# A change to a kernel

A Trainium2 kernel in raw Bass. Each change is traced through the code before it is run; then its result is given, and at the end why.

## The inputs

From the reference program:

~~~python
D_MODEL = 1024
BATCH = 1
SEQ = 256
DEPTH = 4
N_MIXERS = 3
EXPAND = 2
D_INNER = EXPAND * D_MODEL
CONF_KERNEL = 31
SHORT_KERNEL = 3
FOX_HEADS = 16
FOX_HEAD_DIM = D_INNER // FOX_HEADS
Q_BLOCK = 128
NORM_EPS = 1e-6
N_A = (DEPTH + 2) // 3
N_B = (DEPTH + 1) // 3
N_C = DEPTH // 3
DEPTH_2 = 1
HEAD_DIM = 64
REL_BUCKETS = 32
REL_MAX_DIST = 2048
A_HEADS = 8
A_IDX_HEADS = 4
A_IDX_DIM = 64
A_TOPK_MAX = 256
B_HEADS = 8
B_KV_HEADS = 2
B_GROUP = B_HEADS // B_KV_HEADS
B_CMP_LEN = 32
B_CMP_STRIDE = 16
B_SEL_LEN = 64
B_SEL_TOPK_MAX = 16
B_WINDOW = 512
B_Q_BLOCK = 64
C_GROUPS = ((128, 1), (512, 4), (2048, 16))
C_HEADS_PER_GROUP = 4
C_HEADS = C_HEADS_PER_GROUP * len(C_GROUPS)
C_PAD = 2048
REL_HEADS = A_HEADS + B_HEADS + C_HEADS
D_FF = ((8 * D_MODEL + 3 * 256 - 1) // (3 * 256)) * 256
IN_TOTAL = sum(IN_SIZES)
_gather_rows = jax.vmap(lambda a, i: a[i])
_drawn_inputs = setup_inputs
def setup_inputs(seed=0):
    out = dict(first_inputs(seed))
    for name, value in second_inputs(seed + 1).items():
        if name != "x":
            out[name + "_2"] = value
    return out
def setup_inputs(seed=0):
    import zlib
    import numpy as np
    out = dict(_drawn_inputs(seed))
    spreads = {}
    factors = {'a_conv_b': 3.17,
     'a_ln_b': 5.69,
     'b_q_norm': 3.242,
     'b_k_norm': 3.532,
     'qk_norm_g_2': 2.785}
    for name, (base, spread) in spreads.items():
        noise = np.random.default_rng([zlib.crc32(name.encode()), seed]).standard_normal(out[name].shape)
        drawn = base * np.exp(spread * noise) if base else spread * noise
        out[name] = jnp.asarray(drawn.astype(out[name].dtype))
    for name, factor in factors.items():
        out[name] = (out[name] * factor).astype(out[name].dtype)
    return out
~~~

## The kernel

This version passes the check below. Parts that the changes do not touch are left out, as marked.

~~~python
from contextlib import ExitStack
import numpy as np
import concourse.bass as bass
from concourse import mybir
F32 = mybir.dt.float32
F32R = mybir.dt.float32r
ALU = mybir.AluOpType
ACT = mybir.ActivationFunctionType
AX = mybir.AxisListType.X
P = 128
S = 256
TB = S // P
D = 1024
KD = D // P
E = 2048
# ... lines 16 to 18 left out
TAPS = 31
TAPS_DVE = 20
TAPS_POOL = TAPS - TAPS_DVE
# ... lines 22 to 27 left out
NCMP = (S - 32) // 16 + 1
# ... lines 29 to 61 left out
    for tb in range(TB):
# ... lines 63 to 66 left out
        for half in range(2):
# ... lines 68 to 78 left out
def program(nc, t, out):
    ctx = ExitStack()
    with ctx:
# ... lines 82 to 88 left out
        def sem(name):
            return ctx.enter_context(nc.semaphore(name))
        cst = sb("cst", C_END)
        ident = cst[:, C_ID:C_ID + P]
# ... lines 93 to 99 left out
        std = sb("std", 2 * S)
        rr = sb("rr", 2 * S)
# ... lines 102 to 129 left out
        convw = sb("convw", 2 * TAPS * KE)
# ... lines 131 to 148 left out
        Lb = scratch[:, 0:6 * 384].rearrange("p (r w) -> p r w", w=384)
        PT = scratch[:, 2304:2304 + 6 * 384].rearrange("p (r w) -> p r w", w=384)
        bank = [ctx.enter_context(nc.psum_tensor(f"bank{i}", [P, 512], F32)) for i in range(8)]
# ... lines 152 to 164 left out
        mstat = small[:, 64:64 + 18].rearrange("p (r n) -> p r n", r=3)
# ... lines 166 to 176 left out
        half_done = sem("half_done")
# ... lines 178 to 208 left out
        def wait(eng, s, value):
            if value > 0:
                eng.wait_ge(s, value)
# ... lines 212 to 216 left out
        def unit_in(w, segments, dve=False, plain=False):
            parts, at = [], 0
# ... lines 219 to 224 left out
        def unit_block(w, nk, c0, dve=True):
# ... lines 226 to 229 left out
        def unit_rows(w, k0, nk, c0, width, per, dve=True):
# ... lines 231 to 257 left out
        def hs(u):
            return range(first_half[u], first_half[u + 1] if u + 1 < len(first_half) else len(halves))
# ... lines 260 to 278 left out
        def split_ready(pe, h):
            pe.wait_ge(hi_done, n_hi[h])
            if halves[h][4]:
                pe.wait_ge(lo_dve, n_dve(h))
            else:
                pe.wait_ge(lo_pool, n_hi[h] - n_dve(h))
        hi_at, dve_at, pool_at = [0], [0], [0]
        def hi_to(act, h_last):
            while hi_at[0] <= min(h_last, len(halves) - 1):
                h = hi_at[0]
                hi_at[0] += 1
                if not is_split(h):
                    continue
                u, src, k, n, _ = halves[h]
                landed(act, u)
                q = n_hi[h] - 1
                if q >= HALVES:
                    act.wait_ge(half_done, splits[q - HALVES] + 1)
                nc.scalar.copy(piece(whi, h)[:, :, 0:n], src).then_inc(hi_done, 1)
# ... lines 298 to 306 left out
        def lo_dve_to(dve, h_last):
            lo_to(dve, nc.vector, dve_at, True, lo_dve, h_last)
        def lo_pool_to(pool, h_last):
            lo_to(pool, nc.gpsimd, pool_at, False, lo_pool, h_last)
        groups = []
# ... lines 312 to 352 left out
        def plan_fox(ph):
# ... lines 354 to 358 left out
            for s, (kind, i) in enumerate(FOX_PAIRS):
                c0 = (3 if kind == "z" else 2) * E + i * 4 * P
# ... lines 361 to 374 left out
        m_rb, m_n, m_mix = sem("m_rb"), sem("m_n"), sem("m_mix")
        m_hi, m_lo, m_ev = sem("m_hi"), sem("m_lo"), sem("m_ev")
        br_used, br_sum, mix_s, mixed = sem("br_used"), sem("br_sum"), sem("mix_s"), sem("mixed")
        oh_done, ol_done, mh_done, ml_done = sem("oh_done"), sem("ol_done"), sem("mh_done"), sem("ml_done")
# ... lines 379 to 582 left out
        def norm_dve_all(dve, ph, ks=range(KD)):
# ... lines 584 to 616 left out
        def proj_T(pe, g, u, first=False, ph=0, at=None, at_k=None, between=None):
# ... lines 618 to 643 left out
        def proj_wide(pe, m, u, first=False, ph=0):
# ... lines 645 to 670 left out
        def proj_N_split(pe, g, u):
            b = take_bank(pe, g)
            for a, h in enumerate(hs(u)):
                split_ready(pe, h)
                wh, wl = piece(whi, h), piece(wlo, h)
                for tb in range(TB):
                    o, ts = b[:, tb * S:(tb + 1) * S], slice(tb * P, (tb + 1) * P)
                    for k in range(4):
                        first, end = a == 0 and k == 0 and tb == 0, a == 1 and k == 3
# ... lines 680 to 688 left out
        def out_unit(pe, n, i, hi, lo, nk, ready, base):
# ... lines 690 to 704 left out
            for a, h in enumerate(hs(u)):
# ... lines 706 to 708 left out
                for k in range(KD):
# ... lines 710 to 712 left out
                    first, end = kk == 0 and a == 0, kk == nk - 1
# ... lines 714 to 717 left out
        def out_pe_ffn(pe, n):
            for d in range(2):
                for k0, u in n["out"][d]:
                    for i, h in enumerate(hs(u)):
                        split_ready(pe, h)
                        wh, wl = piece(whi, h), piece(wlo, h)
                        ks = range(k0 + 2 * i, k0 + 2 * i + 2)
# ... lines 725 to 728 left out
                        for tb in range(TB):
                            o, ts = bank[4 + 2 * d + tb][:, :], slice(tb * P, (tb + 1) * P)
# ... lines 731 to 739 left out
        def act_ahead(act, u):
            hi_to(act, ahead(u))
# ... lines 742 to 818 left out
        def conf_act(act, n):
# ... lines 820 to 846 left out
            for c in range(KE):
                act.wait_ge(u_done, j * KE + c + 1)
                for i in range(TAPS_POOL):
# ... lines 850 to 863 left out
                    bias = cols[:, ROWB + j * KE + c:ROWB + j * KE + c + 1] if i == 0 else 0.0
                    nc.scalar.activation(tmp[:, m % 4, :], src, ACT.Identity, scale=taps[:, j, k, c:c + 1],
                                         bias=bias).then_inc(tmp_done, 1)
# ... lines 867 to 900 left out
        def conf_pool(pool, n):
            j = n["j"]
            lo_pool_to(pool, last(n["vg"][0][1]))
            for c in range(KE):
                first = (j * KE + c) * TAPS_POOL
# ... lines 906 to 929 left out
        def conf_dve(dve, n):
# ... lines 931 to 967 left out
            for gi, cs in enumerate(TILE_GROUPS):
# ... lines 969 to 973 left out
                pair = len(cs) == 2
# ... lines 975 to 1020 left out
            nc.vector.scalar_tensor_tensor(l_var, l_sums[:, :, 1], 1.0 / E, l_msq, ALU.mult, ALU.subtract).then_inc(var_done, 1)
            def diagonal(i, col):
                for tb in range(TB):
                    nc.vector.tensor_scalar(l_diag[i][:, tb * P:(tb + 1) * P], ident, col[:, tb:tb + 1], None, ALU.mult).then_inc(stat_diag, 1)
# ... lines 1025 to 1030 left out
            def centre(q):
                nc.vector.tensor_tensor(yb[:, 2 * q:2 * q + 2, :], yb[:, 2 * q:2 * q + 2, :], both(3), ALU.add).then_inc(dc_done, 1)
# ... lines 1033 to 1037 left out
            for q in range(KE // 2 + 2):
                if q + 2 < KE // 2:
                    centre(q + 2)
                if q < KE // 2:
                    dve.wait_ge(dc_done, j * (KE // 2) + q + 1)
                    nc.vector.tensor_tensor(yb[:, 2 * q:2 * q + 2, :], yb[:, 2 * q:2 * q + 2, :], both(2), ALU.mult).then_inc(dn_done, 1)
# ... lines 1044 to 1050 left out
        def conf_pe(pe, n):
# ... lines 1052 to 1061 left out
            def stats_turned():
                pe.wait_ge(mean_done, j + 1)
                nc.tensor.transpose(bank[7][:, 0:P], x_sums[:, 0:P], ident)
                nc.tensor.transpose(bank[7][:, P:S], x_sums[:, P:S], ident).then_inc(stat_tr, 1)
# ... lines 1066 to 1068 left out
            for c in range(KE):
# ... lines 1070 to 1082 left out
                for q in SUMS.get(c, ()):
                    pair_sums(q)
                if c in Z_BEHIND:
                    i = Z_BEHIND[c]
                    wait(pe, sz_done, j * 8 + i if i else 0)
# ... lines 1088 to 1090 left out
            pe.wait_ge(shift_done, j + 1)
            proj_T(pe, *n["z"][3], at=z_bank(n, 3))
            pe.wait_ge(sz_done, j * 8 + 2)
            proj_T(pe, *n["z"][4], at=z_bank(n, 4), at_k={(1, 1): lambda: pair_sums(6)})
            proj_T(pe, *n["z"][5], at_k={(0, 2): lambda: pair_sums(7), (0, 7): stats_turned, (1, 3): lambda: spread(0), (1, 6): lambda: spread(1)})
            proj_T(pe, *n["z"][6])
# ... lines 1097 to 1104 stand in the diff
                self.bias_laid = sem(f"{name}_bias_laid")
                self.n_laid = [2 * sum(1 for x in jobs[:i] for part in x["parts"] if "lay" in part) for i in range(len(jobs) + 1)]
                self.nm_done = sem(f"{name}_max_ready")
                self.exp_done = sem(f"{name}_exp_done")
                self.norm_done = sem(f"{name}_probs_ready")
                self.tr_done = sem(f"{name}_probs_transposed")
# ... lines 1111 to 1116 stand in the diff
                return bank[self.o_banks[tile % len(self.o_banks)]]
            def summed(self, p):
                if not self.paired or p < 0:
                    return p + 1
                j = max(i for i in range(len(self.jobs)) if self.first[i] <= p)
                j0 = j - self.jobs[j]["half"]
                return self.first[j0] + 2 * (p - self.first[j]) + self.jobs[j]["half"] + 1
        BLOCKS = ((0, P), (P, 3 * P))
        def spans(part):
            return ((0, NCMP), (P, P + NCMP)) if part.get("cmp") else BLOCKS
        def qk_pe(pe, A, j, ready=None):
            job = A.jobs[j]
            for s, v in job.get("waits", []):
                pe.wait_ge(s, v)
            for i, part in enumerate(job["parts"]):
                p = A.first[j] + i
                wait(pe, A.ttr_done, 2 * (p - 1))
                b = bank[2 + p % 2]
                more = part.get("more", [])
                for tb, (c0, c1) in enumerate(spans(part)):
                    mm = nc.tensor.matmul(b[:, c0:c1], part["q"][:, tb * P:(tb + 1) * P], part["k"][:, 0:c1 - c0],
                                          start=(tb == 0), stop=not more, skip_group_check=True)
                for m, (l, r) in enumerate(more):
                    for tb, (c0, c1) in enumerate(spans(part)):
                        mm = nc.tensor.matmul(b[:, c0:c1], l(tb), r(tb), start=False, stop=(m == len(more) - 1), skip_group_check=True)
                mm.then_inc(A.s_ready, 1)
        def lay_dve(dve, A, j):
            for i, part in enumerate(A.jobs[j]["parts"]):
                p = A.first[j] + i
# ... lines 1146 to 1152 stand in the diff
            for i, part in enumerate(job["parts"]):
                p = A.first[j] + i
                dve.wait_ge(A.s_ready, p + 1)
                if "lay" in part:
                    dve.wait_ge(A.bias_laid, A.n_laid[j + 1])
# ... lines 1158 to 1168 stand in the diff
            if job.get("joint"):
# ... lines 1170 to 1175 stand in the diff
            act.wait_ge(A.nm_done, j + 1)
            for i, part in enumerate(job["parts"]):
# ... lines 1178 to 1184 stand in the diff
            r = j % 3
            n = len(job["parts"])
            dve.wait_ge(A.exp_done, 2 * A.first[j + 1])
            s = sstat[:, r, :].rearrange("p (b i) -> p b i", b=2)[:, :, 0:n]
            f = fstat[:, r, :].rearrange("p (b i) -> p b i", b=2)[:, :, 0:n]
            if job.get("joint"):
                chain(dve, nc.vector.tensor_reduce(jstat[:, r, 2:4], s, AX, ALU.add))
                s, f = jstat[:, r, 2:4], fstat[:, r, 0:2]
            chain(dve, nc.vector.tensor_scalar(s, s, 1e-30, None, ALU.max))
            chain(dve, nc.vector.reciprocal(f, s))
            if job.get("gate") is not None:
                chain(dve, nc.vector.tensor_tensor(f, f, job["gate"], ALU.mult))
            for i, part in enumerate(job["parts"]):
# ... lines 1198 to 1219 stand in the diff
                p = A.first[j] + i
                act.wait_ge(A.tr_done, p + 1)
                wait(act, A.pv_done, A.summed(p - 6))
                rows_, w = (NCMP, S) if part.get("cmp") else (P, 3 * P)
                nc.scalar.copy(PT[0:rows_, p % 6, 0:w], A.tr_bank(p)[0:rows_, 0:w]).then_inc(A.pt_copied, 1)
        def pv_pe(pe, A, j):
            job = A.jobs[j]
            tile, half, mw = job["tile"], job["half"], job["width"]
            for s, v in job.get("v_waits", []):
                pe.wait_ge(s, v)
            if half == 0:
                wait(pe, A.o_done, A.o_base + tile - 1 if tile >= 2 else 0)
            o = A.o_bank(tile)[64 * half:64 * half + mw, :]
            n = len(job["parts"])
            for i, part in enumerate(job["parts"]):
                p = A.first[j] + i
                pe.wait_ge(A.pt_copied, p + 1)
                if part.get("cmp"):
# ... lines 1238 to 1241 left out
                mm.then_inc(A.pv_done, 1)
        def pv_pair_pe(pe, A, j):
            pair = A.jobs[j:j + 2]
            tile = pair[0]["tile"]
            for job in pair:
                for s, v in job.get("v_waits", []):
                    pe.wait_ge(s, v)
            wait(pe, A.o_done, A.o_base + tile + 1 - len(A.o_banks))
            n = len(pair[0]["parts"])
            out = [A.o_bank(tile)[64 * a:64 * a + HD, :] for a in range(2)]
            for i in range(n):
                pe.wait_ge(A.pt_copied, A.first[j + 1] + i + 1)
                parts = [job["parts"][i] for job in pair]
                slot = [(A.first[j + a] + i) % 6 for a in range(2)]
                if parts[0].get("cmp"):
                    for a in range(2):
                        nc.tensor.matmul(out[a][:, 0:S], parts[a]["v"](0), PT[0:NCMP, slot[a], 0:S], start=(i == 0), stop=(i == n - 1))\
                            .then_inc(A.pv_done, 1)
                    continue
                for a in range(2):
                    nc.tensor.matmul(out[a][:, 0:S], parts[a]["v"](0), PT[:, slot[a], 0:S], start=(i == 0), stop=False)
                for a in range(2):
                    nc.tensor.matmul(out[a][:, P:S], parts[a]["v"](1), PT[:, slot[a], S:S + P], start=False, stop=(i == n - 1))\
                        .then_inc(A.pv_done, 1)
# ... lines 1266 to 1283 left out
        for h in range(FH):
            part = {"q": qk[:, h, 0, :], "k": qk[:, h, 1, :], "lay": lambda at, tb, h=h: lay_forget(at, tb, h),
                    "v": lambda sblk, h=h: vb[:, sblk, h * P:(h + 1) * P]}
            fox_jobs.append({"parts": [part], "tile": h, "half": 0, "width": P, "waits": [(f_n, 4 * (h // 2) + 4)],
# ... lines 1288 to 1304 left out
        def fox_act(act, n):
# ... lines 1306 to 1308 left out
            def gates_log(act):
                raw_wait(act, n["ph"], 0)
                nc.scalar.activation(fw[:, 0, :], fw[:, 1, :], ACT.Identity, bias=fb).then_inc(f_e, 1)
# ... lines 1312 to 1314 left out
                nc.scalar.activation(fw[:, 1, :], fw[:, 1, :], ACT.Exp, scale=-1.0).then_inc(f_e, 1)
                act.wait_ge(f_e, 3)
                nc.scalar.activation(fw[:, 1, :], fw[:, 1, :], ACT.Ln, bias=1.0).then_inc(f_e, 1)
            def root(stage):
                act.wait_ge(f_ss, 8 * stage + 8)
                nc.scalar.activation(std[:, :], bank[7][:, :], ACT.Sqrt, scale=1.0 / FD, bias=eps).then_inc(f_std, 1)
# ... lines 1321 to 1383 left out
        def fox_dve(dve, n):
# ... lines 1385 to 1390 left out
            def scale(s):
# ... lines 1392 to 1461 left out
        def fox_pe(pe, n):
# ... lines 1463 to 1498 left out
            def v_half(k0, h):
                split_ready(pe, h)
                wh, wl = piece(whi, h), piece(wlo, h)
                for kk in range(2):
                    k = k0 + kk
                    for tb in range(TB):
                        o, ts = bank[tb][:, :], slice(tb * P, (tb + 1) * P)
# ... lines 1506 to 1618 left out
        def short_dve(dve, n):
# ... lines 1620 to 1622 left out
            for c in range(KE):
# ... lines 1624 to 1658 left out
                nc.vector.tensor_tensor(y_slot(dve, n["y0"] + c), src[:, 0:S], cac[:, c % 2, :], ALU.mult).then_inc(y_raw, 1)
# ... lines 1660 to 1675 left out
        SLOTS = {0: (0,), 1: (1,), 2: (2,), 3: (3,), 6: (4,), 7: (5,), 8: (6, 7), 9: (8,), 10: (9,), 11: (10,), 12: (11,), 13: (12,), 14: (13,)}
# ... lines 1677 to 1687 left out
        AQ, BQ, KS, KW, CQ, CK = 2, 4, 6, 7, 8, 11
# ... lines 1689 to 1691 left out
        rest = vb_flat[:, TB * 1116:TB * E]
# ... lines 1693 to 1708 left out
        def q_of(s0, h):
            half = h % 2
# ... lines 1711 to 1715 left out
        jobs = []
        for hh in range(C_SLOTS):
            parts = []
# ... lines 1719 to 1722 left out
            jobs.append({"parts": parts, "joint": True, "tile": hh // 2, "half": hh % 2, "width": HD})
        for h in range(B_H):
            g = h // (B_H // B_G)
            parts = [{"cmp": True, "q": q_of(BQ, h), "k": half_of(kcT, h)[:, g * NCMP:(g + 1) * NCMP],
                      "bias": lambda tb: cst[:, C_CMP + tb * NCMP:C_CMP + (tb + 1) * NCMP],
                      "v": lambda sblk, g=g: vcN[:, g, :]},
                     {"q": q_of(BQ, h), "k": half_of(qk[:, KS, g, :], h), "bias": bias_of(A_H + h),
                      "v": lambda sblk, g=g: vflat[:, sblk, V_S + g * HD:V_S + (g + 1) * HD]},
                     {"q": q_of(BQ, h), "k": half_of(qk[:, KW, g, :], h), "bias": bias_of(A_H + h),
                      "v": lambda sblk, g=g: vflat[:, sblk, V_W + g * HD:V_W + (g + 1) * HD]}]
            jobs.append({"parts": parts, "gate": gate_s[:, :, 3 * h:3 * h + 3], "tile": 2 + h // 2, "half": h % 2, "width": HD})
        for h in range(A_H):
            part = {"q": q_of(AQ, h), "k": half_of(qk[:, 0, 0, :], h), "bias": bias_of(h),
                    "more": [(lambda tb: ident_r, lambda tb: amask[:, 0:P] if tb == 0 else amask[:, P:3 * P])],
                    "v": lambda sblk: vflat[:, sblk, V_A:V_A + HD]}
            jobs.append({"parts": [part], "tile": 6 + h // 2, "half": h % 2, "width": HD})
        NJ = len(jobs)
        jobs[0]["waits"] = [(m_n, NORMED), (T_loaded, 16 * ROWS_APART)]
# ... lines 1741 to 1759 stand in the diff
        def mix_copy(act, n, f, a):
            u = n["mix"][f][1]
            act.wait_ge(half_done, hs(u)[a] + 1)
            nc.scalar.copy(mixt(2 * f)[:, a, :], mix_bank(n, f, a)[:, S:2 * S]).then_inc(mix_copied, 1)
        def mix_add(dve, n, f, a):
            dve.wait_ge(mix_copied, 2 * f + a + 1)
            nc.vector.tensor_tensor(mixt(2 * f)[:, a, :], mix_bank(n, f, a)[:, 0:S], mixt(2 * f)[:, a, :], ALU.add).then_inc(m_mix, 1)
        def o_high(act, j):
            ts = HI_AT.get(j, ())
            if ts:
                act.wait_ge(AM.o_done, ts[-1] + 1)
                y0 = Y_AT[ts[0]]
                nc.scalar.copy(y_hi[:, y0:y0 + len(ts), :], oT[:, ts[0]:ts[-1] + 1, :]).then_inc(oh_done, 1)
        def o_low(dve, j):
            ts = LO_AT.get(j, ())
            if ts:
                dve.wait_ge(oh_done, list(LO_AT).index(j) + 1)
# ... lines 1777 to 1797 stand in the diff
                for odd in range(2):
                    own = (SEL + 1 - odd) // 2
                    pairs = c_sel[:, 32 * odd:32 * odd + 2 * own].bitcast(F32).rearrange("p (g a) -> p g a", a=2).unsqueeze(3).to_broadcast((P, own, 2, HD))
                    to = sel.rearrange("p (g a e) -> p g a e", a=2, e=HD)[:, odd:SEL:2, :, :]
                    nc.scalar.copy(to, pairs).then_inc(m_hi, 1)
            def index_relu(i):
                for m in range(2 * (i - 5), 2 * (i - 4)):
                    act.wait_ge(i_s, m + 1)
                    wait(act, i_a, m - 3)
# ... lines 1807 to 1809 left out
            def square_heads(src):
                q = count[0]
                wait(act, m_ss, q - 3)
                nc.scalar.activation(msq[q % 4], src, ACT.Square).then_inc(m_sq, 1)
                count[0] += 1
            for i, (kind, g, u) in enumerate(n["in"]):
# ... lines 1816 to 1825 left out
                if kind == "raw":
                    slot = qk[:, SLOTS[i][0], :, :].rearrange("p a t -> p (a t)")
# ... lines 1828 to 1833 left out
                    elif i >= 4:
                        nc.scalar.copy(slot, b[:, :]).then_inc(m_raw, 1)
# ... lines 1836 to 1872 left out
                if i == 15:
                    act.wait_ge(m_ss, NORMED)
                    nc.scalar.activation(std[:, :], bank[7][:, :], ACT.Sqrt, scale=1.0 / HD, bias=eps).then_inc(m_std, 1)
                    nc.scalar.activation(kstd, bank[4][:, 64:94], ACT.Sqrt, scale=1.0 / HD, bias=eps).then_inc(m_std, 1)
                if i == 16:
                    act.wait_ge(m_rr, 1)
                    for at, part in zip(mrr, (m_rows, m_low)):
                        nc.scalar.copy(at[part, :], rr[part, :]).then_inc(m_hi, 1)
                if i == 10:
                    for g2 in range(2):
                        act.wait_ge(k_mm, 5)
                        nc.scalar.copy(vcN[:, g2, :], bank[5][0:NCMP, 64 + 64 * g2:128 + 64 * g2]).then_inc(k_v, 1)
            for f in range(BEFORE):
# ... lines 1886 to 1904 stand in the diff
            for p, (h, _, _, _) in enumerate(n["br"]):
                hi_to(act, h + 3)
                if p < 6:
# ... lines 1908 to 1914 stand in the diff
            out_act(act, n)
        def br_bank(p):
            return bank[(2, 3, 0, 1, 4, 5, 6, 7, 2, 3, 0, 1)[p]]
        def mix_high(act, d2):
            act.wait_ge(mixed, d2 + 1)
# ... lines 1920 to 1924 left out
        def mixers_dve(dve, n):
            rms_dve(dve, n["ph"])
            lo_dve_to(dve, last(n["in"][1][2]))
            for i in range(4):
# ... lines 1929 to 1940 left out
                nc.vector.tensor_tensor(qk[:, SLOTS[i][0], :, :], bank[g % 2][:, :].rearrange("p (a t) -> p a t", t=S),
                                        rr_both(), ALU.mult).then_inc(m_ev, 1)
# ... lines 1943 to 1958 left out
            for m in range(8):
# ... lines 1960 to 1965 left out
                if h == 0:
                    nc.vector.tensor_scalar(at, rel4[:, m % 4, 0:w], vflat[:, tb, V_IW:V_IW + 1], None, ALU.mult).then_inc(i_a, 1)
                else:
                    nc.vector.scalar_tensor_tensor(at, rel4[:, m % 4, 0:w], vflat[:, tb, V_IW + h:V_IW + h + 1], at,
                                                   ALU.mult, ALU.add).then_inc(i_a, 1)
            dve.wait_ge(i_a, 8)
            for tb in range(TB):
                at = isc[:, 0:P] if tb == 0 else isc[:, P:3 * P]
                mk = cst[:, C_MASK + P:C_MASK + S] if tb == 0 else cst[:, C_MASK:C_MASK + S]
                nc.vector.tensor_tensor(at, at, mk, ALU.add).then_inc(i_a, 1)
# ... lines 1976 to 1978 left out
            for r in range(TOPK // 8):
                for tb in range(TB):
                    at = isc[:, 0:P] if tb == 0 else isc[:, P:3 * P]
                    wait(dve, i_top, done[tb])
# ... lines 1983 to 1985 left out
                for tb in range(TB):
                    at = isc[:, 0:P] if tb == 0 else isc[:, P:3 * P]
                    wait(dve, i_top, done[tb])
                    nc.vector.match_replace(at, best[:, tb, :], at, -3.0e38).then_inc(i_top, 1)
# ... lines 1990 to 1992 left out
            for tb in range(TB):
                at = slice(0, P) if tb == 0 else slice(P, 3 * P)
                nc.vector.tensor_scalar(amask[:, at], isc[:, at], -2.0e38, NEG, ALU.is_gt, ALU.mult).then_inc(i_m, 1)
            nc.vector.tensor_copy(ident_r, ident).then_inc(i_m, 1)
            dve.wait_ge(m_std, 1)
            nc.vector.reciprocal(rr[:, :], std[:, :]).then_inc(m_rr, 1)
# ... lines 1999 to 2001 left out
            nc.vector.scalar_tensor_tensor(kcT, kraw, cols[:, QK2 + 3:QK2 + 4], kstd, ALU.mult, ALU.mult).then_inc(k_fin, 1)
            for i, (at, part, other) in enumerate(zip(mrr, (m_rows, m_low), (m_low, m_rows))):
                dve.wait_ge(m_hi, 3 + i)
                nc.vector.tensor_tensor(at[other, :], rr[part, :], at[part, :].bitcast(F32), ALU.subtract).then_inc(m_lo, 1)
            gain = {0: cols[:, QK2 + 1:QK2 + 2], AQ: gq[:, 1:2], BQ: gq[:, 2:3], KS: cols[:, QK2 + 3:QK2 + 4],
                    CQ: gq[:, 3:4], CK: cols[:, QK2 + 5:QK2 + 6]}
            def scale(m, q, b):
# ... lines 2009 to 2013 left out
                nc.vector.scalar_tensor_tensor(flat, flat, gcol, b[:, 0:wd], ALU.mult, ALU.mult).then_inc(m_n, 1)
            order_q = EARLY + LATE
            for at in SPREAD:
                for m in SPREAD[at]:
                    scale(m, order_q[m], bank[2 + m % 4])
                if at >= NU:
                    lo_dve_to(dve, hs(n["mix"][1][1])[at - NU])
                    mix_add(dve, n, 0, at - NU)
                elif at == NU - 2:
                    lo_dve_to(dve, last(n["mix"][0][1]))
# ... lines 2024 to 2050 stand in the diff
                dve.wait_ge(mix_s, p + 1)
                gt = mixt(2 * p)
                nc.vector.tensor_tensor(gt, gt, br_bank(p)[:, :].rearrange("p (a t) -> p a t", t=S), ALU.mult).then_inc(br_used, 1)
                dve.wait_ge(br_used, p + 1)
                if 4 <= p < 8:
                    nc.vector.tensor_tensor(gt, gt, mixt(2 * (p - 4)), ALU.add).then_inc(br_sum, 1)
                if p >= 8:
                    dve.wait_ge(br_sum, p - 7)
                    nc.vector.tensor_tensor(gt, gt, mixt(2 * (p - 4)), ALU.add).then_inc(mixed, 1)
# ... lines 2060 to 2063 left out
        def bass_view(ap):
            got = []
            for g in range(B_G):
                a = ap[:, g, 0:S]
                got.append(bass.AP(tensor=a.tensor, offset=a.offset, ap=[list(a.ap[0]), [16, NCMP], [2, LC]]))
            return got
        def mixers_pe(pe, n):
            def sums(q):
                pe.wait_ge(m_sq, q + 1)
                c0 = C_E2 + 30 - 2 * (q // 4)
                nc.tensor.matmul(bank[7][32 * (q % 4):32 * (q % 4) + 32, :], cst[:, c0:c0 + 32], msq[q % 4],
                                 start=(q < 4), stop=(q >= NORMED - 4)).then_inc(m_ss, 1)
            def spreads(i):
                for m in SPREAD.get(i, ()):
# ... lines 2078 to 2080 left out
                    wait(pe, m_n, m - 3)
# ... lines 2082 to 2086 left out
            for i, (kind, g, u) in enumerate(n["in"]):
# ... lines 2088 to 2107 left out
                if 4 <= i < 8:
                    if i == 4:
                        pe.wait_ge(m_ev, 2)
                    for m in range(2 * (i - 4), 2 * (i - 3)):
                        tb, h = divmod(m, IDX_H)
                        wait(pe, i_r, m - 1)
                        half = h % 2
# ... lines 2115 to 2128 left out
                if i == 9:
# ... lines 2130 to 2132 left out
                    for g2 in range(B_G):
                        nc.tensor.transpose(bank[5][0:NCMP, 64 + 64 * g2:128 + 64 * g2], vcT[0:64, g2 * NCMP:(g2 + 1) * NCMP],
                                            ident[0:64, 0:64]).then_inc(k_mm, 1)
            while pend:
                sums(pend.pop(0))
            for f in range(BEFORE):
                for a in range(2):
                    mix_half(pe, n, f, a)
                    spreads(NU + 2 * f + a)
            def branch(p):
                h, c, ends, tiles = n["br"][p]
                b = br_bank(p)
                if p < 2:
                    pe.wait_ge(AM.ttr_done, 2 * NP)
                elif p < 4:
                    pe.wait_ge(m_mix, 24)
                elif p < 6 or p == 7:
                    pe.wait_ge(AM.pt_copied, NP)
                elif p == 6:
# ... lines 2152 to 2158 stand in the diff
                    cs = slice(c + a * P, c + (a + 1) * P)
                    mm = products(b[:, a * S:(a + 1) * S], [((wh[:, k, cs], wl[:, k, cs]), (y_hi[:, y, :], h_lo[:, l, :]))
# ... lines 2161 to 2179 stand in the diff
        NAT_AT_GU = (8, 10, 12, 14)
        h_copied, h_added = sem("h_copied"), sem("h_added")
        def ffn_act(act, n):
            rms_act(act, n["ph"])
            for i, (g, u) in enumerate(n["gu"]):
                if i == 2:
                    for r in range(4):
                        norm_high(act, n["ph"], r, u)
                act_ahead(act, u)
# ... lines 2189 to 2200 left out
                wait(act, y_raw, n["y0"] + i - 1 if i >= 2 else 0)
# ... lines 2202 to 2208 left out
        def ffn_dve(dve, n):
            rms_dve(dve, n["ph"])
            for i, (g, u) in enumerate(n["gu"]):
# ... lines 2212 to 2226 left out
                nc.vector.tensor_tensor(y_slot(dve, n["y0"] + i), src[:, S:2 * S], sg[:, i % 2, :], ALU.mult).then_inc(y_raw, 1)
# ... lines 2228 to 2360 left out
~~~

## The check

Each version is built for the chip and then run in the instruction-level simulator with its race detector on. The run must end, and the outputs must be finite and agree with the reference within bounds. A version can fail by a data race, a semaphore race, a deadlock, NaN or inf, wrong values, a read of memory that it has not written, or a refusal by the build. The simulator fills memory that was never written with NaN and refuses most reads of bytes that still belong to an earlier tile. The race detector takes semaphore waits and drains, with what follows from them, as order. Queue order serves between TensorE's matmuls and transposes, except in the row-tile case below; on another engine it does not order a compute instruction's write after an earlier compute instruction's read, whatever the distance. It also counts as data races, when nothing orders them, two engines on one PSUM bank and 32-partition quadrant, reads included; two matmuls from different row tiles of one tiling mode into one bank and quadrant; and two Pool instructions in which different Q7 cores both read or both write the same 16 partitions, the cores being counted from each operand's start partition. A wait on an engine's compute instruction covers its earlier compute instructions. Most reads of SBUF or PSUM bytes last written under another tensor's name are refused, padding included.

## Change 1, to the kernel above

~~~diff
--- before.py
+++ after.py
@@ -1097,8 +1097,9 @@
             proj_T(pe, *n["z"][7])
             out_pe(pe, n, y_hi, y_lo, KE, y_split, n["y0"])
         class Jobs:
-            def __init__(self, name, jobs, o_done, o_base=0, tr_banks=(4, 5), o_banks=(6, 7), paired=False):
+            def __init__(self, name, jobs, o_done, o_base=0, tr_banks=(4, 5), o_banks=(6, 7), paired=False, slots=None):
                 self.jobs, self.tr_banks, self.o_banks, self.paired = jobs, tr_banks, o_banks, paired
+                self.slots = slots or [Lb[:, i, :] for i in range(6)]
                 self.first = [sum(len(x["parts"]) for x in jobs[:i]) for i in range(len(jobs) + 1)]
                 self.s_ready = sem(f"{name}_logits_ready")
                 self.ttr_done = sem(f"{name}_bias_added")
@@ -1111,6 +1112,8 @@
                 self.pt_copied = sem(f"{name}_transposes_copied")
                 self.pv_done = sem(f"{name}_values_summed")
                 self.o_done, self.o_base = o_done, o_base
+            def slot(self, p):
+                return self.slots[p % len(self.slots)]
             def tr_bank(self, p):
                 return bank[self.tr_banks[p % len(self.tr_banks)]]
             def o_bank(self, tile):
@@ -1146,7 +1149,7 @@
                 if "lay" in part:
                     wait(dve, A.tr_done, p - 5)
                     for tb, (c0, c1) in enumerate(BLOCKS):
-                        part["lay"](Lb[:, p % 6, c0:c1], tb).then_inc(A.bias_laid, 1)
+                        part["lay"](A.slot(p)[:, c0:c1], tb).then_inc(A.bias_laid, 1)
         def scores_dve(dve, A, j):
             job = A.jobs[j]
             r = j % 3
@@ -1158,11 +1161,15 @@
                 else:
                     wait(dve, A.tr_done, p - 5)
                 for tb, (c0, c1) in enumerate(spans(part)):
-                    bias = Lb[:, p % 6, c0:c1] if "lay" in part else part["bias"](tb)
-                    nc.vector.tensor_tensor_reduce(Lb[:, p % 6, c0:c1], bank[2 + p % 2][:, c0:c1], bias, 1.0,
+                    bias = A.slot(p)[:, c0:c1] if "lay" in part else part["bias"](tb)
+                    nc.vector.tensor_tensor_reduce(A.slot(p)[:, c0:c1], bank[2 + p % 2][:, c0:c1], bias, 1.0,
                                                    -3.0e38, ALU.add, ALU.max, mstat[:, r, 3 * tb + i:3 * tb + i + 1])\
                         .then_inc(A.ttr_done, 1)
             dve.wait_ge(A.ttr_done, 2 * A.first[j + 1])
+            max_dve(dve, A, j)
+        def max_dve(dve, A, j):
+            job = A.jobs[j]
+            r = j % 3
             n = len(job["parts"])
             m = mstat[:, r, :].rearrange("p (b i) -> p b i", b=2)[:, :, 0:n]
             d = nstat[:, r, :].rearrange("p (b i) -> p b i", b=2)[:, :, 0:n]
@@ -1170,6 +1177,44 @@
                 chain(dve, nc.vector.tensor_reduce(jstat[:, r, 0:2], m, AX, ALU.max))
                 m, d = jstat[:, r, 0:2], nstat[:, r, 0:2]
             nc.vector.tensor_scalar(d, m, -1.0, 1e29, ALU.mult, ALU.min).then_inc(A.nm_done, 1)
+        def qk_pair_pe(pe, A, J, i):
+            pair = A.jobs[2 * J:2 * J + 2]
+            if i == 0:
+                for job in pair:
+                    for s, v in job.get("waits", []):
+                        pe.wait_ge(s, v)
+            wait(pe, A.ttr_done, 2 * (A.first[2 * J] + 2 * i))
+            parts = [job["parts"][i] for job in pair]
+            more = parts[0].get("more", [])
+            for tb in range(TB):
+                for a, part in enumerate(parts):
+                    c0, c1 = spans(part)[tb]
+                    mm = nc.tensor.matmul(bank[2 + a][:, c0:c1], part["q"][:, tb * P:(tb + 1) * P], part["k"][:, 0:c1 - c0],
+                                          start=(tb == 0), stop=not more, skip_group_check=True)
+                    if tb and not more:
+                        mm.then_inc(A.s_ready, 1)
+            for m in range(len(more)):
+                for a, part in enumerate(parts):
+                    l, r = part["more"][m]
+                    for tb, (c0, c1) in enumerate(spans(part)):
+                        mm = nc.tensor.matmul(bank[2 + a][:, c0:c1], l(tb), r(tb), start=False, stop=(m == len(more) - 1), skip_group_check=True)
+                    if m == len(more) - 1:
+                        mm.then_inc(A.s_ready, 1)
+        def scores_pair_dve(dve, A, J, i):
+            dve.wait_ge(A.s_ready, A.first[2 * J] + 2 * i + 2)
+            for a in range(2):
+                j = 2 * J + a
+                part = A.jobs[j]["parts"][i]
+                p = A.first[j] + i
+                wait(dve, A.tr_done, p + 1 - len(A.slots))
+                for tb, (c0, c1) in enumerate(spans(part)):
+                    nc.vector.tensor_tensor_reduce(A.slot(p)[:, c0:c1], bank[2 + a][:, c0:c1], part["bias"](tb), 1.0,
+                                                   -3.0e38, ALU.add, ALU.max, mstat[:, j % 3, 3 * tb + i:3 * tb + i + 1])\
+                        .then_inc(A.ttr_done, 1)
+        def max_pair_dve(dve, A, J):
+            dve.wait_ge(A.ttr_done, 2 * A.first[2 * J + 2])
+            for j in (2 * J, 2 * J + 1):
+                max_dve(dve, A, j)
         def exps_act(act, A, j):
             job = A.jobs[j]
             r = j % 3
@@ -1178,7 +1223,7 @@
                 p = A.first[j] + i
                 for tb, (c0, c1) in enumerate(spans(part)):
                     nm = nstat[:, r, tb:tb + 1] if job.get("joint") else nstat[:, r, 3 * tb + i:3 * tb + i + 1]
-                    nc.scalar.activation(Lb[:, p % 6, c0:c1], Lb[:, p % 6, c0:c1], ACT.Exp, bias=nm, scale=1.0,
+                    nc.scalar.activation(A.slot(p)[:, c0:c1], A.slot(p)[:, c0:c1], ACT.Exp, bias=nm, scale=1.0,
                                          accum_out=sstat[:, r, 3 * tb + i:3 * tb + i + 1]).then_inc(A.exp_done, 1)
         def norm_dve(dve, A, j):
             job = A.jobs[j]
@@ -1198,22 +1243,20 @@
                 p = A.first[j] + i
                 for tb, (c0, c1) in enumerate(spans(part)):
                     fac = fstat[:, r, tb:tb + 1] if job.get("joint") else fstat[:, r, 3 * tb + i:3 * tb + i + 1]
-                    nc.vector.tensor_scalar(Lb[:, p % 6, c0:c1], Lb[:, p % 6, c0:c1], fac, None, ALU.mult)\
+                    nc.vector.tensor_scalar(A.slot(p)[:, c0:c1], A.slot(p)[:, c0:c1], fac, None, ALU.mult)\
                         .then_inc(A.norm_done, 1)
-        def tr_pe(pe, A, j, which=(0, 1, 2)):
+        def tr_pe(pe, A, j):
             for i, part in enumerate(A.jobs[j]["parts"]):
-                if i not in which:
-                    continue
                 p = A.first[j] + i
                 pe.wait_ge(A.norm_done, 2 * p + 2)
                 wait(pe, A.pt_copied, p + 1 - len(A.tr_banks))
                 b = A.tr_bank(p)
                 if part.get("cmp"):
                     for tb in range(TB):
-                        mm = nc.tensor.transpose(b[0:NCMP, tb * P:(tb + 1) * P], Lb[:, p % 6, tb * P:tb * P + NCMP], ident)
+                        mm = nc.tensor.transpose(b[0:NCMP, tb * P:(tb + 1) * P], A.slot(p)[:, tb * P:tb * P + NCMP], ident)
                 else:
                     for m in range(3):
-                        mm = nc.tensor.transpose(b[:, m * P:(m + 1) * P], Lb[:, p % 6, m * P:(m + 1) * P], ident)
+                        mm = nc.tensor.transpose(b[:, m * P:(m + 1) * P], A.slot(p)[:, m * P:(m + 1) * P], ident)
                 mm.then_inc(A.tr_done, 1)
         def pt_act(act, A, j):
             for i, part in enumerate(A.jobs[j]["parts"]):
@@ -1741,19 +1784,18 @@
         jobs[C_SLOTS]["waits"] = [(k_fin, 1)]
         jobs[C_SLOTS]["v_waits"] = [(k_v, 3)]
         jobs[C_SLOTS + B_H]["waits"] = [(i_m, 3)]
-        AM = Jobs("m", jobs, sem("m_output_used"), tr_banks=(4, 5, 7), o_banks=(6,), paired=True)
+        AM = Jobs("m", jobs, sem("m_output_used"), tr_banks=(4, 5, 7), o_banks=(6,), paired=True,
+                  slots=[Lb[:, i, :] for i in range(6)] + [rest[:, 384 * i:384 * (i + 1)] for i in range(3)]
+                  + [std[:, 0:384], rr[:, 0:384], convw[:, 512:896]])
+        NPAIR = NJ // 2
         BEFORE = 2
-        SHARE = [1] * NJ
         SPREAD = {NU - 2: range(0, 4), NU - 1: range(4, 8), NU: range(8, 12), NU + 1: range(12, NORMED)}
-        HI_AT = {13: (0, 1), 14: (2, 3), 15: (4, 5), 16: (6,), 18: (7,), 20: (8,), 21: (9,)}
-        LO_AT = {14: (0, 1), 15: (2, 3), 16: (4, 5), 17: (6,), 19: (7,), 21: (8,), 22: (9,)}
+        HI_AT = {6: (0, 1), 7: (2, 3), 8: (4, 5), 9: (6, 7), 10: (8,), 11: (9,)}
+        LO_AT = {J + 1: ts for J, ts in HI_AT.items()}
         Y_AT = [8, 9, 10, 11, 12, 13, 14, 15, 0, 1]
         L_AT = [12, 13, 14, 15, 20, 21, 8, 9, 10, 11]
         NP = sum(len(x["parts"]) for x in jobs)
-        assert 2 * BEFORE + sum(SHARE) == 24 and len(SHARE) == NJ
-        def filler_at(j):
-            m = 2 * BEFORE + sum(SHARE[:j])
-            return [divmod(i, 2) for i in range(m, m + SHARE[j])]
+        assert BEFORE + NPAIR == 12
         mix_copied = sem("mix_copied")
         def mix_bank(n, f, a):
             return bank[(n["mix"][0][0] + 2 * f + a) % 2]
@@ -1777,21 +1819,23 @@
                 y0, l0 = Y_AT[ts[0]], L_AT[ts[0]]
                 nc.vector.tensor_tensor(h_lo[:, l0:l0 + len(ts), :], oT[:, ts[0]:ts[-1] + 1, :],
                                         y_hi[:, y0:y0 + len(ts), :].bitcast(F32), ALU.subtract).then_inc(ol_done, 1)
-        def mix_half(pe, n, f, a):
+        def mix_half(pe, n, f, a, ks=range(KD)):
             g, u = n["mix"][0][0], n["mix"][f][1]
             b = mix_bank(n, f, a)
-            if f == 0:
-                wait(pe, *groups[g - 2 + a])
-            else:
-                pe.wait_ge(m_mix, 2 * f + a - 1)
             h = hs(u)[a]
-            split_ready(pe, h)
+            if ks[0] == 0:
+                if f == 0:
+                    wait(pe, *groups[g - 2 + a])
+                else:
+                    pe.wait_ge(m_mix, 2 * f + a - 1)
+                split_ready(pe, h)
             wh, wl = piece(whi, h), piece(wlo, h)
-            for k in range(KD):
+            for k in ks:
                 nc.tensor.matmul(b[:, :], wh[:, k, :], xhl[:, k, :, :].rearrange("p s t -> p (s t)"), start=(k == 0), stop=False,
                                  skip_group_check=True)
                 mm = nc.tensor.matmul(b[:, 0:S], wl[:, k, :], xh[:, k, :], start=False, stop=(k == KD - 1), skip_group_check=True)
-            mm.then_inc(half_done, 1)
+            if ks[-1] == KD - 1:
+                mm.then_inc(half_done, 1)
         def mixers_act(act, n):
             rms_act(act, n["ph"])
             def spread_rows():
@@ -1886,19 +1930,24 @@
                 act_ahead(act, n["mix"][f][1])
                 for a in range(2):
                     mix_copy(act, n, f, a)
-            for j in range(NJ + 1):
-                if j < NJ:
-                    for f, a in filler_at(j):
-                        hi_to(act, hs(n["mix"][f][1])[a] + 3)
-                    exps_act(act, AM, j)
-                if j >= 1:
-                    pt_act(act, AM, j - 1)
-                if j < NJ:
-                    for f, a in filler_at(j):
-                        if a == 1:
-                            act_ahead(act, n["mix"][f][1])
-                        mix_copy(act, n, f, a)
-                o_high(act, j)
+            for J in range(NPAIR + 2):
+                f = BEFORE + J
+                if J >= 2:
+                    pt_act(act, AM, 2 * J - 3)
+                if 1 <= J <= NPAIR:
+                    act_ahead(act, n["mix"][f - 1][1])
+                    mix_copy(act, n, f - 1, 1)
+                if J < NPAIR:
+                    hi_to(act, hs(n["mix"][f][1])[0] + 3)
+                if 1 <= J <= NPAIR:
+                    exps_act(act, AM, 2 * J - 1)
+                    pt_act(act, AM, 2 * J - 2)
+                if J < NPAIR:
+                    hi_to(act, hs(n["mix"][f][1])[1] + 3)
+                    mix_copy(act, n, f, 0)
+                    exps_act(act, AM, 2 * J)
+                if J <= NPAIR:
+                    o_high(act, J)
             def gates(p):
                 nc.scalar.activation(mixt(2 * p), mixt(2 * p), ACT.Sigmoid).then_inc(mix_s, 1)
             act.wait_ge(m_mix, 24)
@@ -1908,7 +1957,7 @@
                     gates(2 * p)
                     gates(2 * p + 1)
                 if p == 1:
-                    o_high(act, NJ + 1)
+                    o_high(act, NPAIR + 1)
                 if p >= 9:
                     mix_high(act, p - 9)
             mix_high(act, 3)
@@ -2024,27 +2073,37 @@
             lo_dve_to(dve, hs(n["mix"][2][1])[0])
             dve.wait_ge(g_s, 1)
             mix_add(dve, n, 1, 0)
-            for j in range(NJ + 2):
-                if j < NJ:
-                    scores_dve(dve, AM, j)
+            for J in range(NPAIR + 2):
+                f = BEFORE + J
+                three = J < NPAIR and len(jobs[2 * J]["parts"]) == 3
+                if J < NPAIR:
+                    scores_pair_dve(dve, AM, J, 0)
                 else:
-                    lo_dve_to(dve, n["br"][0][0] + 1 + j - NJ)
-                if 1 <= j <= NJ:
-                    norm_dve(dve, AM, j - 1)
-                if j < NJ:
-                    for f, a in filler_at(j):
-                        lo_dve_to(dve, hs(n["mix"][f][1])[a] + 2)
-                if j == 0:
-                    mix_add(dve, n, 1, 1)
-                elif j <= NJ:
-                    for f, a in filler_at(j - 1):
-                        mix_add(dve, n, f, a)
-                if j >= 2 and jobs[j - 2]["half"] == 1:
-                    tile = jobs[j - 2]["tile"]
-                    dve.wait_ge(AM.pv_done, AM.first[j - 1])
+                    lo_dve_to(dve, n["br"][0][0] + 1 + J - NPAIR)
+                if J <= NPAIR:
+                    mix_add(dve, n, f - 1, 1)
+                if 1 <= J <= NPAIR:
+                    norm_dve(dve, AM, 2 * J - 2)
+                if three:
+                    scores_pair_dve(dve, AM, J, 1)
+                elif J < NPAIR:
+                    max_pair_dve(dve, AM, J)
+                if J < NPAIR:
+                    lo_dve_to(dve, hs(n["mix"][f][1])[0] + 2)
+                if three:
+                    scores_pair_dve(dve, AM, J, 2)
+                    max_pair_dve(dve, AM, J)
+                if J >= 2:
+                    tile = J - 2
+                    dve.wait_ge(AM.pv_done, AM.first[2 * J - 2])
                     nc.vector.tensor_copy(oT[:, tile, :], AM.o_bank(tile)[:, 0:S]).then_inc(AM.o_done, 1)
-                o_low(dve, j)
-            o_low(dve, NJ + 2)
+                if 1 <= J <= NPAIR:
+                    norm_dve(dve, AM, 2 * J - 1)
+                if J < NPAIR:
+                    mix_add(dve, n, f, 0)
+                    lo_dve_to(dve, hs(n["mix"][f][1])[1] + 2)
+                o_low(dve, J)
+            o_low(dve, NPAIR + 2)
             for p, (h, _, _, _) in enumerate(n["br"]):
                 lo_dve_to(dve, h + (3 if p < 8 else 2))
                 dve.wait_ge(half_done, h + 1)
@@ -2152,7 +2211,7 @@
                     pe.wait_ge(AM.o_done, 10)
                 else:
                     pe.wait_ge(br_used, p - 7)
-                pe.wait_ge(ol_done, (1, 3, 7)[p // 4])
+                pe.wait_ge(ol_done, (1, 3, 6)[p // 4])
                 split_ready(pe, h)
                 wh, wl = piece(whi, h), piece(wlo, h)
                 for a in range(2):
@@ -2161,19 +2220,30 @@
                                                             for k, (y, l) in enumerate(tiles)])
                 if ends:
                     mm.then_inc(half_done, 1)
-            for j in range(NJ + 2):
-                if j < NJ:
-                    qk_pe(pe, AM, j)
-                    for f, a in filler_at(j):
-                        mix_half(pe, n, f, a)
+            for J in range(NPAIR + 2):
+                f = BEFORE + J
+                three = J < NPAIR and len(jobs[2 * J]["parts"]) == 3
+                if J < NPAIR:
+                    qk_pair_pe(pe, AM, J, 0)
+                    mix_half(pe, n, f, 0, range(0, 4))
                 else:
-                    branch(j - NJ)
-                if 1 <= j <= NJ:
-                    tr_pe(pe, AM, j - 1, (0, 1))
-                if j >= 2 and jobs[j - 2]["half"] == 1:
-                    pv_pair_pe(pe, AM, j - 3)
-                if 1 <= j <= NJ:
-                    tr_pe(pe, AM, j - 1, (2,))
+                    branch(J - NPAIR)
+                if three:
+                    qk_pair_pe(pe, AM, J, 1)
+                if three and J < 2:
+                    mix_half(pe, n, f, 0, range(4, KD))
+                if J >= 2:
+                    pv_pair_pe(pe, AM, 2 * J - 4)
+                if 1 <= J <= NPAIR:
+                    tr_pe(pe, AM, 2 * J - 2)
+                if three:
+                    qk_pair_pe(pe, AM, J, 2)
+                if J < NPAIR and not (three and J < 2):
+                    mix_half(pe, n, f, 0, range(4, KD))
+                if J < NPAIR:
+                    mix_half(pe, n, f, 1)
+                if 1 <= J <= NPAIR:
+                    tr_pe(pe, AM, 2 * J - 1)
             for p in range(2, 12):
                 branch(p)
             out_pe(pe, n, m_hl, m_hl[:, KD:2 * KD, :], KD, ml_done)
~~~

### Trace

1. The diff in order.
- `Jobs.__init__` gains `slots`, default six `Lb` rows. `slot(p)` is new.
- `lay_dve`, `scores_dve`, `exps_act`, `norm_dve`, `tr_pe` use `A.slot(p)`. `tr_pe` loses `which`.
- `max_dve` is split out of `scores_dve`. It touches `mstat`, `nstat`, `jstat`, `nm_done`.
- `qk_pair_pe`, `scores_pair_dve`, `max_pair_dve` are new: banks 2 and 3, `s_ready`, `ttr_done`.
- `AM` gets 12 slots: 6 of `Lb`, 3 of `rest`, one each of `std`, `rr`, `convw[:, 512:896]`.
- `HI_AT`/`LO_AT` are regrouped from 7 groups to 6. `filler_at` goes, and `mix_half` takes `ks`.
- The ACT, DVE and PE loops run over pairs J = 0..NPAIR+1. The `ol_done` constants become (1, 3, 6).

2. Sizes. Tiles `hh // 2`, `2 + h // 2`, `6 + h // 2` with B_H = A_H = 8 and ten tiles give C_SLOTS = 4, NJ = 20, NPAIR = 10, so `BEFORE + NPAIR == 12` holds. B jobs have 3 parts and A jobs 1. The C parts are in lines left out; three groups and `mstat`'s width suggest 3, giving NP = 44. The `waits` sit on jobs 0, 4 and 12, all even, and `qk_pair_pe` takes them at i = 0.

3. Banks 2 and 3. `wait(pe, A.ttr_done, 2 * (A.first[2 * J] + 2 * i))`: J=0, i=1 gives 4, and the pair (0,0) added 2 parts x 2 blocks = 4. J=3, i=2: 2*(18+4) = 44; 18+4 parts scored give 44. J=9: first = 42, 84. Both banks are read out before reuse. `s_ready` gains 2 per i, and DVE waits for `first + 2i + 2`. Could interleaved matmuls from the two row halves share a bank? a=0 writes `bank[2]` and a=1 `bank[3]`, and `start=(tb == 0)` clears only its own bank, so no. The `more` matmuls use all 128 rows, another tiling mode, and follow on the TensorE queue.

4. Is a slot overwritten too soon? `wait(dve, A.tr_done, p + 1 - len(A.slots))` asks for p-11 transposes, which includes p-12. J=2, a=1, i=0: p=15, needs 4, i.e. job 1 part 0 transposed. `tr_pe(pe, AM, 2 * J - 1)` at J=1 transposes job 1 before `qk_pair_pe` of J=2. No cycle. J=9: p=43 needs 32, long met. Transposes and exps run in job order, so the counts hold.

5. The three-deep rings. At J, job 2J+1 takes the row of job 2J-2.
- `mstat`: was the read in `max_dve(2J-2)` ordered before the DVE write of scores J? For J ≥ 2, `norm_dve(2J-3)` follows it in the prior iteration and its `chain` waits cover earlier DVE instructions. For J=1, job 3 reuses job 0's row; job 0 is joint, and `chain(dve, nc.vector.tensor_reduce(jstat...` already waits for the read. `chain`'s body is left out; its use between dependent instructions shows it waits.
- `nstat`: `max_pair_dve` of J overwrites job 2J-2's row. `norm_dve(dve, AM, 2 * J - 2)` stands ahead of it and waits for `exp_done` of that job. Row of job 2J-3: `norm_dve(2J-3)` in J-1 waited.
- `sstat`: exps of 2J-1 wait for `nm_done` 2J, and `norm_dve(2J-4)` was ahead of that max on DVE. Exps of 2J wait for max of J, behind `norm_dve(2J-3)`.
- `jstat[0, 0:2]` at J=1: `norm_dve(0)` waits for exps that waited for `nm_done`. All closed.

6. PT ring of six. A three-part pair fills all six. `pt_act(2J-2)` waits for `summed(p - 6)`. J=3: job 4, p=12, p-6=6 is job 2 part 0; `summed` = 6+0+0+1 = 7. `pv_pair_pe(pe, AM, 2)` at J=3 stands before `tr_pe(4)` and needs `pt_act(3)`, first in ACT's iteration 3. Transition: job 12, p=36 asks 31, from the pair 10/11 at J=7, also ahead of `tr_pe(12)`. No cycle.

7. Transpose and output banks. `tr_pe(2J-1)`, last part, wants `pt_copied` ≥ first[2J-1], i.e. job 2J-2 copied. ACT does that after `exps_act(2J-1)`, whose `nm_done` came in iteration J-1. Bank 6: `o_done` ≥ J-2, given by DVE's copy in iteration J-1. That copy waits for `pv_done` = first[2J-2] of its own J, met by `pv_pair_pe` in the same J.

8. The mix halves. The split call runs k 0..3 then 4..7 in bank 0 or 1; between them only banks 2, 3, 4, 5, 6, 7 are written, so the accumulation survives. `half_done` rises only at `ks[-1] == KD - 1`. `m_mix` for (2,0) needs 3, met by `mix_add(1,0)` before the loop; (2,1) needs 4, met by `mix_add(dve, n, f - 1, 1)` at J=0. At J=10 the last `mix_add(11,1)` makes 24. For J ≥ 2 with three parts, the second half sits behind `qk_pair_pe(J, 2)`, which needs scores (J,1), which need `mix_copy(f-1,1)` early in ACT's J. ACT's `hi_to(...[1] + 3)` follows `pt_act(2J-2)`, and PE reaches that transpose before the second half, so nothing waits in a ring. The weight reach of +3 and +2 is as before. `HALVES` is left out, yet each half is now issued no later against those calls than the loops require.

9. End of the loop. PE J=10: `branch(0)` wants `ttr_done` 88 and `ol_done` 1, given at J=7. ACT `o_high(10)` wants `o_done` 9, from DVE J=10, which needs `pv_pair_pe(16)` and `pt_act(17)`, both earlier. J=11: `pt_act(19)`, `pv_pair_pe(18)`, copy of tile 9. Then `o_high(NPAIR + 1)` at p == 1 and `o_low(12)` give groups 6 of 6. Branches 0-3 use tiles 0,1 (1 group), 4-7 tiles 2-5 (3), 8-11 the rest (6). The run Y_AT[6:8] = 14,15 and L_AT[6:8] = 8,9 is contiguous.

10. The borrowed memory. First use is J=1, p = 6..11. `std`: its reader is `nc.vector.reciprocal(rr[:, :], std[:, :])` with `m_rr`; ACT waits for it, raises `m_hi`, and DVE waits for `m_hi` 3. `rr`: read by the ACT copies (`m_hi`) and the subtracts (`m_lo`), upstream of the spread products and `m_n`, which jobs[0] waits for. Width 512 ≥ 384. `rest` is 2*932 = 1864 wide, ≥ 1152; what lives there is in lines left out, so a live tenant cannot be tested. `convw` has 992 columns; 512:896 lies in the taps of j = 1 if laid out by j. The `_2` inputs form a second model following the first, so conf j = 1 should be finished, though the phase order is not printed. Each slot is written whole over the spans that are read, under its own tensor's name; cmp parts transpose only the 15 columns they wrote.

11. Earlier writes of `y_hi`. Tiles 0,1 now go at J=6 after exps(12), whose max covers every product and score up to job 13. Only `norm_dve(11)` and the last B value sums remain, and no printed line puts their operands in `y_hi`. `h_lo` writes come at the same stage or later.

12. Weighing. Counts, rings and cycles close. The riskiest new access is the DVE write of slots 6 to 11 into `rest`, `std`, `rr` and `convw`; for `std` and `rr` it is closed by the `m_hi` wait and `jobs[0]["waits"]`, and for the other two it rests on unseen lines. No printed line shows a fault, so a pass is the forecast.

Verdict before the run: it passes the check (chance of passing: 77 in 100).

### Result

The version passed the check. It also gave the right result on a Trainium2 chip.

## Why change 1 passed

A near version failed with a data race:

~~~text
RaceCondition: Single-core race (core 0)
WRITE(small_68) without proper synchronization with prior op READ(small_68) which is Activation instruction #1215, but this WRITE is only synchronized with Activation instructions through #1214.
Prior Instruction I-18673 : ACT Activation wait:S[m_max_ready]>=11 out=[dt.float32@vb_60_set+2232:[[4096, 128], [1, 15]], dt.float32@small_68_set+110:[[256, 128], [1, 1]]] in=[dt.float32@vb_60_set+2232:[[4096, 128], [1, 15]], dt.float32@small_68_set+90:[[256, 128], [1, 1]], 1, 0] func=ActivationFunctionType.Exp  update:S[m_exp_done]++1
[cut]
~~~

From that version to this one:

~~~diff
--- before.py
+++ after.py
@@ -2079,6 +2079,4 @@
                 if J < NPAIR:
                     scores_pair_dve(dve, AM, J, 0)
-                    if not three:
-                        max_pair_dve(dve, AM, J)
                 else:
                     lo_dve_to(dve, n["br"][0][0] + 1 + J - NPAIR)
@@ -2089,4 +2087,6 @@
                 if three:
                     scores_pair_dve(dve, AM, J, 1)
+                elif J < NPAIR:
+                    max_pair_dve(dve, AM, J)
                 if J < NPAIR:
                     lo_dve_to(dve, hs(n["mix"][f][1])[0] + 2)
~~~

The place most easily broken is the three-row `nstat` ring, now shared by jobs taken in pairs. `max_pair_dve` of pair J rewrites, for job 2J+1, the row (`j % 3`) of job 2J-2, whose exps ACT issues only at the end of its iteration J-1. The order comes from `norm_dve(dve, AM, 2 * J - 2)`, which stands ahead of the max and executes `dve.wait_ge(A.exp_done, 2 * A.first[j + 1])`.

The near version put `max_pair_dve` directly after `scores_pair_dve(dve, AM, J, 0)` when `three` is false, ahead of that wait. The prior read in its message has `wait:S[m_max_ready]>=11`, so job 10. Its output at `vb_60_set+2232` with `[1, 15]` fits a cmp part in slot 6: p = 30, and 30 % 12 = 6. Job 10 uses row 1. The message prints no writer; likely it is the max of job 13 (13 % 3 = 1), in J = 6, the first pair without three parts. DVE was ordered only through #1214, the read being #1215.

The rule comes from the message and the check: a write needs a wait that covers the earlier read on another engine. Three-part pairs already took their max after `norm_dve`; the moved `elif J < NPAIR` gives one-part pairs the same order. The chip run also gave the right result.

The trace in hindsight. The forecast was right. Step 5 decided it: its `nstat` line names the exact order that the near version lacked, though step 12 ranked the borrowed slots as riskier.

Step 7: the "last part, wants `pt_copied` ≥ first[2J-1]" holds for three-part jobs; a one-part job wants first[2J-1] - 2.

Step 8: "PE reaches that transpose before the second half" holds for J ≥ 2, the range the step names. It does not carry to J = 1, where `if three and J < 2` runs k 4..7 of the split call before `tr_pe(pe, AM, 0)`; its pieces were requested earlier, so no ring.

Step 11: "Only `norm_dve(11)` and the last B value sums remain" is false: the pairs of J = 7, 8 and 9 still have products and scores to come.

Steps 2, 5 (`chain`), 8 (`HALVES`), 10 (`rest`, `convw`) and 11 rested partly on left-out lines; the pass shows no fault there on this run.

To carry over. When jobs are regrouped so that two are scored per trip over a three-row statistics ring, find for each row the last reader on the other engine, and check that its completion wait stands before the new write for every job shape, one-part pairs included.
